# Retiming of the memory-row loads, their square sums, and the broadcast of their reciprocal norms across the first key and score-weight steps

A Trainium2 kernel in raw Bass, reviewed for correctness before it was run.

## The reference

~~~python
import jax, jax.numpy as jnp
from jax import lax
import numpy as np
D_MODEL = 1024
BATCH = 1
SEQ = 1024
DEPTH = 1
CHUNK = 64
N_MEM = 256
EPS = 1e-6
GLA_HEADS = 4
GLA_DK = 64
GLA_DV = 128
GLA_WIDTH = GLA_HEADS * GLA_DV
GLA_KW = GLA_HEADS * GLA_DK
GATE_RANK = 16
GATE_TAU = 16.0
SG_WIDTH = D_MODEL - GLA_WIDTH
SG_GROUPS = 4
SG_GROUP_CH = SG_WIDTH // SG_GROUPS
SG_BLOCK = 128
X_HEADS = 4
X_HEAD_DIM = D_MODEL // X_HEADS
D_FF = -(-8 * D_MODEL // (3 * 256)) * 256
OFF_Q = 0
OFF_K = OFF_Q + GLA_KW
OFF_V = OFF_K + GLA_KW
OFF_G = OFF_V + GLA_WIDTH
OFF_A = OFF_G + GLA_WIDTH
OFF_U = OFF_A + GATE_RANK
OFF_SV = OFF_U + SG_WIDTH
D_IN = OFF_SV + SG_WIDTH
kernel_name = "hybrid_gla_gmlp_memxattn_sandwich"
def rmsnorm(x, g):
    xf = x.astype(jnp.float32)
    y = xf * lax.rsqrt(jnp.mean(xf * xf, axis=-1, keepdims=True) + EPS)
    return (y * g.astype(jnp.float32)).astype(x.dtype)
def layernorm(x, g, b):
    xf = x.astype(jnp.float32)
    mu = jnp.mean(xf, axis=-1, keepdims=True)
    var = jnp.mean(jnp.square(xf - mu), axis=-1, keepdims=True)
    y = (xf - mu) * lax.rsqrt(var + EPS)
    return (y * g.astype(jnp.float32) + b.astype(jnp.float32)).astype(x.dtype)
def gla_mixer(q, k, v, g, a_lr, w_gate_up, b_gate, onorm):
    B, S, _ = q.shape
    nc = S // CHUNK
    qc = q.reshape(B, nc, CHUNK, GLA_HEADS, GLA_DK).astype(jnp.float32) * (GLA_DK ** -0.5)
    kc = k.reshape(B, nc, CHUNK, GLA_HEADS, GLA_DK).astype(jnp.float32)
    vc = v.reshape(B, nc, CHUNK, GLA_HEADS, GLA_DV).astype(jnp.float32)
    loga = jax.nn.log_sigmoid((a_lr @ w_gate_up + b_gate).astype(jnp.float32)) / GATE_TAU
    loga = loga.reshape(B, nc, CHUNK, GLA_HEADS, GLA_DK)
    cum = jnp.cumsum(loga, axis=2)
    cum_end = cum[:, :, -1:]
    k_dec = kc * jnp.exp(cum_end - cum)
    u_c = jnp.einsum('bnchk,bnchv->nbhkv', k_dec, vc)
    a_c = jnp.moveaxis(jnp.exp(cum_end[:, :, 0]), 1, 0)
    def step(state, inp):
        a, u = inp
        state = a[..., None] * state + u
        return state, state
    s0 = jnp.zeros((B, GLA_HEADS, GLA_DK, GLA_DV), jnp.float32)
    _, states = lax.scan(step, s0, (a_c, u_c))
    o = jnp.einsum('bnchk,nbhkv->bnchv', qc, states).reshape(B, S, GLA_HEADS, GLA_DV)
    o = o * lax.rsqrt(jnp.mean(o * o, axis=-1, keepdims=True) + EPS)
    o = o.reshape(B, S, GLA_WIDTH) * onorm.astype(jnp.float32)
    return (o * jax.nn.silu(g.astype(jnp.float32))).astype(q.dtype)
def spatial_gating_mixer(u, sv, ln_g, ln_b, w_s, b_s):
    B, S, _ = u.shape
    nb = S // SG_BLOCK
    u = jax.nn.gelu(u)
    sv = layernorm(jax.nn.gelu(sv), ln_g, ln_b)
    pos = jnp.arange(SG_BLOCK) // CHUNK
    mask = (pos[None, :] <= pos[:, None]).astype(w_s.dtype)
    svb = sv.reshape(B, nb, SG_BLOCK, SG_GROUPS, SG_GROUP_CH)
    z = jnp.einsum('gij,bnjgc->bnigc', w_s * mask, svb) + b_s.T[None, None, :, :, None]
    return u * z.reshape(B, S, SG_WIDTH)
def memory_cross_attention(xn, memn, w_xq, w_xkv, w_xo):
    B, S, _ = xn.shape
    q = (xn @ w_xq).reshape(B, S, X_HEADS, X_HEAD_DIM)
    kv = memn @ w_xkv
    k = kv[..., :D_MODEL].reshape(B, N_MEM, X_HEADS, X_HEAD_DIM)
    v = kv[..., D_MODEL:].reshape(B, N_MEM, X_HEADS, X_HEAD_DIM)
    s = jnp.einsum('bshd,bmhd->bhsm', q, k).astype(jnp.float32) * (X_HEAD_DIM ** -0.5)
    p = jax.nn.softmax(s, axis=-1).astype(v.dtype)
    o = jnp.einsum('bhsm,bmhd->bshd', p, v).reshape(B, S, D_MODEL)
    return o @ w_xo
def swiglu_ffn(xn, w_gu, w_down):
    h = xn @ w_gu
    return (jax.nn.silu(h[..., :D_FF]) * h[..., D_FF:]) @ w_down
def setup_inputs(seed: int = 0) -> dict:
    key = jax.random.key(seed)
    ks = jax.random.split(key, 24)
    L = DEPTH
    def w(k, shape, fan_in):
        return jax.random.normal(k, shape, jnp.float32) * (fan_in ** -0.5)
    def gain(k, shape):
        return 1.0 + 0.02 * jax.random.normal(k, shape, jnp.float32)
    def small(k, shape):
        return 0.02 * jax.random.normal(k, shape, jnp.float32)
    return {
        "x": jax.random.normal(ks[0], (BATCH, SEQ, D_MODEL), jnp.float32),
        "mem": jax.random.normal(ks[1], (BATCH, N_MEM, D_MODEL), jnp.float32),
        "norm_mix_pre": gain(ks[2], (L, D_MODEL)),
        "w_in": w(ks[3], (L, D_MODEL, D_IN), D_MODEL),
        "w_gate_up": w(ks[4], (L, GATE_RANK, GLA_KW), GATE_RANK),
        "b_gate": 0.5 + 0.1 * jax.random.normal(ks[5], (L, GLA_KW), jnp.float32),
        "gla_onorm": gain(ks[6], (L, GLA_WIDTH)),
        "sg_ln_g": gain(ks[7], (L, SG_WIDTH)),
        "sg_ln_b": small(ks[8], (L, SG_WIDTH)),
        "w_spatial": 0.5 * w(ks[9], (L, SG_GROUPS, SG_BLOCK, SG_BLOCK), SG_BLOCK),
        "b_spatial": gain(ks[10], (L, SG_GROUPS, SG_BLOCK)),
        "w_out": w(ks[11], (L, GLA_WIDTH + SG_WIDTH, D_MODEL), GLA_WIDTH + SG_WIDTH),
        "norm_mix_post": gain(ks[12], (L, D_MODEL)),
        "norm_x_pre": gain(ks[13], (L, D_MODEL)),
        "norm_mem": gain(ks[14], (L, D_MODEL)),
        "w_xq": w(ks[15], (L, D_MODEL, D_MODEL), D_MODEL),
        "w_xkv": w(ks[16], (L, D_MODEL, 2 * D_MODEL), D_MODEL),
        "w_xo": w(ks[17], (L, D_MODEL, D_MODEL), D_MODEL),
        "norm_x_post": gain(ks[18], (L, D_MODEL)),
        "norm_ffn_pre": gain(ks[19], (L, D_MODEL)),
        "w_ffn_gu": w(ks[20], (L, D_MODEL, 2 * D_FF), D_MODEL),
        "w_ffn_down": w(ks[21], (L, D_FF, D_MODEL), D_FF),
        "norm_ffn_post": gain(ks[22], (L, D_MODEL)),
    }
def reference(x, mem, norm_mix_pre, w_in, w_gate_up, b_gate, gla_onorm, sg_ln_g, sg_ln_b,
              w_spatial, b_spatial, w_out, norm_mix_post, norm_x_pre, norm_mem, w_xq, w_xkv,
              w_xo, norm_x_post, norm_ffn_pre, w_ffn_gu, w_ffn_down, norm_ffn_post):
    for l in range(DEPTH):
        xn = rmsnorm(x, norm_mix_pre[l])
        h = xn @ w_in[l]
        gla_out = gla_mixer(h[..., OFF_Q:OFF_K], h[..., OFF_K:OFF_V], h[..., OFF_V:OFF_G],
                            h[..., OFF_G:OFF_A], h[..., OFF_A:OFF_U],
                            w_gate_up[l], b_gate[l], gla_onorm[l])
        sg_out = spatial_gating_mixer(h[..., OFF_U:OFF_SV], h[..., OFF_SV:D_IN],
                                      sg_ln_g[l], sg_ln_b[l], w_spatial[l], b_spatial[l])
        mix = jnp.concatenate([gla_out, sg_out], axis=-1) @ w_out[l]
        x = x + rmsnorm(mix, norm_mix_post[l])
        xa = memory_cross_attention(rmsnorm(x, norm_x_pre[l]), rmsnorm(mem, norm_mem[l]),
                                    w_xq[l], w_xkv[l], w_xo[l])
        x = x + rmsnorm(xa, norm_x_post[l])
        f = swiglu_ffn(rmsnorm(x, norm_ffn_pre[l]), w_ffn_gu[l], w_ffn_down[l])
        x = x + rmsnorm(f, norm_ffn_post[l])
    return x
_drawn_inputs = setup_inputs
def setup_inputs(seed=0):
    import zlib
    import numpy as np
    out = dict(_drawn_inputs(seed))
    spreads = {}
    factors = {'gla_onorm': 5.458,
     'sg_ln_g': 8.0,
     'sg_ln_b': 8.0,
     'b_spatial': 5.197,
     'norm_mix_post': 3.613,
     'norm_x_pre': 4.205,
     'norm_mem': 2.992,
     'norm_x_post': 13.821,
     'norm_ffn_pre': 11.247,
     'norm_ffn_post': 22.961}
    for name, (base, spread) in spreads.items():
        noise = np.random.default_rng([zlib.crc32(name.encode()), seed]).standard_normal(out[name].shape)
        drawn = base * np.exp(spread * noise) if base else spread * noise
        out[name] = __import__('jax').numpy.asarray(drawn.astype(out[name].dtype))
    for name, factor in factors.items():
        out[name] = (out[name] * factor).astype(out[name].dtype)
    return out
~~~

## The kernel before

This version passed the check below.

Parts that the change does not touch are left out, as marked.

~~~python
from contextlib import ExitStack
import concourse.bass as bass
from concourse import mybir
F32 = mybir.dt.float32
F32R = mybir.dt.float32r
ACT = mybir.ActivationFunctionType
ALU = mybir.AluOpType
AX = mybir.AxisListType
P = 128
EPS = 1e-6
CHUNK = 64
HEADS = 4
DK, DV = 64, 128
RANK = 16
GATE_TAU = 16.0
MM_BANKS = 3
LAG = 3
RING = 8
def build(nc, x, x_t, mem, mem_t, w_in, w_a, w_gate_up, b_gate, sg_ln_g, sg_ln_b,
          w_spatial, w_out, norm_mix_post, w_xq, w_xkv,
          w_xo, norm_x_post, norm_ffn_pre, w_ffn_gu, w_ffn_down, norm_ffn_post, out):
    _, T, D = x.shape
    NM = mem.shape[1]
    KT, TT, MT = D // P, T // P, NM // P
    CW = 512
    GW = HEADS * DV
    KW = HEADS * DK
    DFF = w_ffn_down.shape[1]
    FT = DFF // P
    FP = FT // 2
    XD = D // HEADS
# ... lines 32 to 34 left out
    s_dram = nc.dram_tensor("score_weights", [8, P, 2 * CW], F32, kind="Internal").ap()
    o_dram = nc.dram_tensor("output_weights", [8, P, 2 * CW], F32, kind="Internal").ap()
    x_dram = nc.dram_tensor("residual", [TT, P, D], F32, kind="Internal").ap()
    h_dram = {name: nc.dram_tensor("hidden_" + name, [FP, P, CW], F32, kind="Internal").ap()
              for name in ("a11", "a12", "a21", "a22", "s1", "s2", "s3", "s4")}
    wd_dram = nc.dram_tensor("down_sums", [FP, P, 4, CW], F32, kind="Internal").ap()
    CHUNKS = [("xk", 0), ("xk", 1), ("xq", 0), ("xq", 1), ("xv", 0), ("xv", 1), ("xo", 0), ("xo", 1),
              ("qk", 0), ("v", 0), ("g", 0), ("sv", 0), ("u", 0), ("wo", 0), ("wo", 1),
              ("s", 0), ("s", 1), ("o", 0), ("o", 1)]
    CNO = {c: n for n, c in enumerate(CHUNKS)}
    SRC = {"xk": (w_xkv, 0), "xv": (w_xkv, 8), "xo": (w_xo, 0), "qk": (w_in, 0), "v": (w_in, 4), "g": (w_in, 8),
           "sv": (w_in, 12), "u": (w_in, 16), "wo": (w_out, 0), "s": (s_dram, 0), "o": (o_dram, 0)}
    NPIECE = 4 * len(CHUNKS)
    NRAW, NRAW_DEEP, DEEP = 3, 7, 20
# ... lines 49 to 56 left out
    NSPLIT = splits(NPIECE - 1)
    WARM = 13
    SEQ = [("p1", 0), ("p2", 0), ("p1", 1), ("p2", 1)]
# ... lines 60 to 65 left out
    PNO = {p: n for n, p in enumerate(SEQ)}
    WD_LAG = 2
    NPROD = len(SEQ)
    T_OF = {"p5": 1, "p7": 2, "p6": 3, "p4": 4}
    DOWN = ["p1", "p2", "p6", "p5", "p7", "p3", "p4"]
    A_OF = {"p1": "a11", "p2": "a12", "p6": "s2", "p5": "s1", "p7": "s3", "p3": "s4", "p4": "a22"}
    B_OF = {"p5": 0, "p7": 1, "p4": 2, "p6": 3}
    PAIRS = len(DOWN) * FP
    def pair_in_ring(m):
        return m < PAIRS - FP
    ORDER = []
# ... lines 77 to 81 left out
    POS = {m: n for n, m in enumerate(ORDER)}
    STEPS = []
# ... lines 84 to 94 left out
    SNO = {s: n for n, s in enumerate(STEPS)}
    def chunk_of(s):
        return CNO[("qk", 0)] if s[0] in ("q", "k") else CNO[(s[0], s[1])]
    FIRST = {chunk_of(s): n for n, s in reversed(list(enumerate(STEPS)))}
    LAST = {chunk_of(s): n for n, s in enumerate(STEPS)}
# ... lines 100 to 103 left out
    TR_AT = {n: [] for n in range(len(STEPS) + LAG)}
# ... lines 105 to 109 left out
    XT_AT = dict(zip((12, 15, 25, 26, 27, 28, 30, 32), (0, 1, 6, 7, 2, 3, 4, 5)))
    XT_NO = {k: n for n, k in enumerate(XT_AT.values())}
    XT_BEFORE = dict(zip((10, 12, 14, 16, 18, 20, 22, 24), XT_AT.values()))
    X_SQUARE = {24: (0,), 26: (1,), 48: (2,), 49: (3, 4), 50: (5, 6), 51: (7,)}
    TRS = [g for n in sorted(TR_AT) for g in TR_AT[n]]
    TRNO = {g: n for n, g in enumerate(TRS)}
    TR_PAIR = [0 if kind == "mix" else (i + 1) % 2 if kind == "xn3" else (n + 1) % 2 for n, (kind, i) in enumerate(TRS)]
    SPLIT_AT = {n: [] for n in range(len(STEPS))}
# ... lines 118 to 129 left out
    JOBS = [("mem", 0), ("mem", 1)] + [("x", t) for t in range(TT)]
# ... lines 131 to 135 left out
    JNO = {j: n for n, j in enumerate(JOBS)}
# ... lines 137 to 143 left out
    XHS = [(n, t) for n in ("xn2", "xn3") for t in range(TT)]
    XHNO = {g: n for n, g in enumerate(XHS)}
    ctx = ExitStack()
    with ctx:
        base = (nc.sbuf_base + 63) // 64 * 64
        K = 1024
        at = {}
        pos = base
        for name, size in (("columns", 128), ("act_hi", 32 * K), ("act_lo", 32 * K), ("w_hi", 32 * K), ("w_lo", 32 * K),
                           ("raw", 12 * K), ("resid", 32 * K), ("half", 16 * K), ("tok", 8 * K),
                           ("gain", 4 * K), ("spare", 2 * K), ("small", 0)):
            at[name] = pos
# ... lines 156 to 184 left out
        raw_a = place("raw_a", [P, KT, RANK], F32, at["half"])
        tok = place("tok", [P, 2, D], F32, at["tok"])
        state = place("state", [P, 2, 2, 2, P], F32, at["tok"])
        aT = place("aT", [P, T], F32, at["tok"] + 4 * K)
        gain = place("gain", [P, D], F32, at["gain"])
        spare = place("spare", [P, CW], F32, at["spare"])
# ... lines 191 to 201 left out
        VECTORS = [("mem", KT), ("mix", KT), ("x", KT), ("gla", HEADS), ("bsp", HEADS)]
        NVEC = sum(w for _, w in VECTORS)
# ... lines 204 to 218 left out
        rstd = little("rstd", [P, 4, 4])
        mem_rstd, x_rstd, x_eps = little("mem_rstd", [P, MT]), little("x_rstd", [P, TT]), little("x_eps", [P, TT])
        bn = little("bn", [P, 6])
        mv = little("mv", [P, 2, 2])
        top = little("top", [P, 2, 2])
        den = little("den", [P, 2, 2])
        wraw = [[place("wraw0", [P, 2, CW], F32, at["raw"]), place("wraw1", [P, 2, CW], F32, at["raw"] + 4 * K)],
                [place("wraw2", [P, 2, CW], F32, at["resid"] + 16 * K), place("wraw3", [P, 2, CW], F32, at["tok"])]]
        gain_pre = place("gain_pre", [P, D], F32, at["raw"] + 8 * K)
        t2 = [place(f"t2_{i}", [P, CW], F32, at["gain"] + 2 * i * K) for i in range(2)]
# ... lines 229 to 235 left out
        s2b, s4b, r11, r21 = (ffn[:, i, :] for i in (1, 2, 3, 6))
        wdh = [place("wd0", [P, 2, CW], F32, at["tok"] + 4 * K), ffn[:, 4:6, :]]
        wd = [wdh[i // 2][:, i % 2, :] for i in range(4)]
        wraw.append([wdh[1], wdh[0]])
        pair3 = place("pair3", [P, 2, CW], F32, at["tok"] + 4 * K)
        pairs = [v[:, :, :] for v in (wraw[0][0], wraw[0][1], wraw[1][1], pair3)]
        last_hi = [place("last_hi0", [P, 8, 2, CW], F32R, at["act_hi"]),
# ... lines 243 to 282 left out
        ps = ctx.enter_context(nc.psum_tensor("ps", [P, 8, CW], F32))
        Z, TR, U, O = 3, 4, 6, 7
        SUF = TR
# ... lines 286 to 301 left out
        XX, YY = (4, 5, 2, 3), (0, 1, 6, 7)
        def sem(name):
            return ctx.enter_context(nc.semaphore(name))
# ... lines 305 to 307 left out
        gains_landed = sem("gains_landed")
        tok_landed = [sem(f"tok_landed{i}") for i in range(2)]
        x_back = [sem(f"x_back{i}") for i in range(TT)]
        stored, out_stored = [sem(f"stored{i}") for i in range(9)], sem("out_stored")
# ... lines 312 to 367 left out
        def tr_source(g):
# ... lines 369 to 371 left out
            elif kind == "probs":
                return [half[:, i, h * P:(h + 1) * P] for h in range(4)] + \
                       [tok[:, i % 2, h * P:(h + 1) * P] for h in range(4)]
            else:
                v = tok[:, i % 2, :]
            return [v[:, k * P:(k + 1) * P] for k in range(KT)]
        def tr_target(g, b, hi):
# ... lines 379 to 681 left out
        def _(act):
            own = [0]
            def link(ins):
                own[0] += 1
                ins.then_inc(act_own, 1)
                act.wait_ge(act_own, own[0])
            memd = mem[0].rearrange("(t p) d -> t p d", p=P)
            xd = x[0].rearrange("(t p) d -> t p d", p=P)
            JUNK = ps[:, Z, :]
# ... lines 691 to 704 left out
            def in_square(g):
                kind, t = g
                act.wait_ge(tok_landed[t % 2], 16 * (1 if kind == "mem" else t // 2 + 2))
                square(g, [tok[:, t % 2, 0:CW], tok[:, t % 2, CW:D]])
                if kind == "mem" or t + 2 < TT:
                    u = t if kind == "mem" else t + 2
                    act.dma_start(tok[:, t % 2, :], xd[u]).then_inc(tok_landed[t % 2], 16)
            def tr_evac(g):
                n = TRNO[g]
# ... lines 714 to 750 left out
            def evac(n):
# ... lines 752 to 756 left out
                elif kind == "xo":
# ... lines 758 to 763 left out
                    nc.scalar.activation(stage_of(m), bank(n), ACT.Copy,
                                         scale=mem_rstd[:, t % MT:t % MT + 1]).then_inc(free_act, 1)
                elif kind == "k":
                    act.wait_ge(mm_done, n + 1)
# ... lines 768 to 819 left out
                elif kind == "s":
                    act.wait_ge(top_ready, 8 * b + t + 1)
                    dst = half[:, t, :] if b == 0 else tok[:, t % 2, 0:CW]
                    if b == 1 and t >= 2:
                        act.wait_ge(tr_done, TRNO["probs", t - 2] + 1)
# ... lines 825 to 858 left out
                act.wait_ge(resid_ready, TT + (4 if t < 7 else 8))
                nc.scalar.activation(sums12_hi[:, t - 4, 0:4, :], resid[:, t, 0:CW].rearrange("p (a n) -> p a n", a=4),
                                     ACT.Copy).then_inc(s1_hi, 1)
            def sum2_in(t):
                act.wait_ge(s2_sum, t - 3)
                nc.scalar.activation(sums12_hi[:, t - 4, 4:8, :], resid[:, t, CW:D].rearrange("p (a n) -> p a n", a=4),
                                     ACT.Copy).then_inc(s2_hi, 1)
            def sum34_in(t):
                cols = slice((t - 4) * P, (t - 3) * P)
                act.wait_ge(s4_sum, t - 3)
                act.wait_ge(mm_done, len(STEPS))
                nc.scalar.activation(sums34_hi[:, :, cols], resid[:, t - 4, :].rearrange("p (a n) -> p a n", a=8),
                                     ACT.Copy).then_inc(s34_hi, 1)
            def gu_evac(n):
                kind, i = SEQ[n]
                act.wait_ge(prod, n + 1)
                if kind == "p1":
                    if i >= 2:
                        act.wait_ge(h0_done, i - 1)
                    nc.scalar.activation(p1b[i % 2], ps[:, x_bank(i), :], ACT.Copy).then_inc(p1_done, 1)
                elif kind == "p5":
                    if i < 3:
                        act.wait_ge(s2_ready, 4)
                    else:
                        act.wait_ge(p5_stored[i % 3], 16 * (i // 3))
                    if i - 3 >= FP:
                        act.wait_ge(pool_sums, 3 * (i - 3 - FP) + 2)
                    nc.scalar.activation(p5b[i % 3], ps[:, y_bank(i), :], ACT.Copy).then_inc(p5_done, 1)
                elif kind == "p6":
                    if i >= 2:
                        act.wait_ge(u2_stored[i % 2], 16 * (i // 2))
                    if i - 2 >= FP:
                        act.wait_ge(pool_sums, 3 * (i - 2 - FP) + 3)
                    nc.scalar.activation(u2b[i % 2], ps[:, x_bank(i), :], ACT.Copy).then_inc(u2_done, 1)
                    act.wait_ge(g0_done, i + 1)
                    nc.scalar.activation(p1b[i % 2], p1b[i % 2], ACT.Silu).then_inc(silu0_done, 1)
                elif kind == "p4":
                    if i >= 2:
                        act.wait_ge(h1_done, i - 1)
                    nc.scalar.activation(g1b[i % 2], ps[:, x_bank(i), :], ACT.Silu).then_inc(silu1_done, 1)
            def dn_copy(kind):
                act.wait_ge(prod, NPROD + FP * (DOWN.index(kind) + 1))
                banks, c = {"p1": (XX, c11), "p6": (XX, c12), "p5": (YY, c22)}[kind]
                for h in range(2):
                    b = banks[2 * h]
                    nc.scalar.activation(c[h], ps[:, b:b + 2, :], ACT.Copy).then_inc(c_part[kind], 1)
            def xt_split(k):
                act.wait_ge(xt_landed[k], 16)
                if k < 2:
                    act.wait_ge(mem_lo, KT)
                elif k < 6:
                    act.wait_ge(lo_split, splits(DEEP - 1))
                else:
                    for no in range(3, 6):
                        act.wait_ge(stored[no], 16 * stage_uses(no, 16))
                nc.scalar.activation(act_hi[:, k, :], xT_raw[:, k, :], ACT.Copy,
                                     scale=pre["mix"][:, k:k + 1]).then_inc(xt_hi, 1)
            nc.scalar.preload_act_table_set("natural_log_exp_and_others")
            for h in range(2):
                act.wait_ge(mem_landed[h], 16)
                for k in ((0, 1), (4, 5, 6, 7))[h]:
                    nc.scalar.activation(memT_hi[:, k, :], mem_raw(k), ACT.Copy,
                                         scale=pre["mem"][:, k:k + 1]).then_inc(mem_hi, 1)
                split(h)
            for t in range(MT):
                act.dma_start(tok[:, t, :], memd[t]).then_inc(tok_landed[t], 16)
            split(2)
            split(3)
            for n in range(len(STEPS)):
                kv = n > 0 and STEPS[n - 1][0] in ("xk", "xv")
                new = n > 0 and STEPS[n - 1][:2] in (("wo", 1), ("o", 1))
                if kv or new:
                    evac(n - 1)
                for g in TR_AT[n]:
                    tr_evac(g)
                if n > 0 and not kv and not new:
                    evac(n - 1)
                for p in SPLIT_AT[n]:
                    split(p)
                if n == SNO["o", 1, 0]:
                    nc.scalar.preload_act_table_set("silu_and_others")
                if n == len(STEPS) - 1:
                    ring_in(0)
                    ring_in(1)
                if n in XT_AT:
                    xt_split(XT_AT[n])
                if n == 3:
                    in_square(("mem", 0))
                    in_square(("mem", 1))
                for t in X_SQUARE.get(n, ()):
                    in_square(("x", t))
                if new:
                    new_tile(STEPS[n - 1][0], STEPS[n - 1][2])
                for kind, t in TR_AT[n]:
                    if kind == "xn3" and t >= 4:
                        sum1_in(t)
                        sum2_in(t)
            tr_evac(("xn3", 6))
            evac(len(STEPS) - 1)
            ring_in(2)
            ring_in(3)
            sum1_in(6)
            sum2_in(6)
            new_tile("o", 7)
            ring_in(4)
            for t in (4, 5, 6):
                sum34_in(t)
            tr_evac(("xn3", 7))
            ring_in(5)
            gu_evac(0)
            sum2_in(7)
            ring_in(6)
            gu_evac(2)
            ring_in(7)
            sum34_in(7)
            for n in range(NPROD):
                if n == 3:
                    gu_evac(4)
                    gu_evac(5)
                elif n == 5:
                    gu_evac(6)
                elif n not in (0, 2, 4, 6):
                    gu_evac(n)
                if n + RING < NPROD:
                    ring_in(n + RING)
                elif (n + RING - NPROD) % 2:
                    pair_in((n + RING - NPROD) // 2)
            for m in range(PAIRS):
                kind = DOWN[m // FP]
                if m % FP == FP - 1 and kind in ("p1", "p6", "p5"):
                    dn_copy(kind)
                if m + 4 in POS and pair_in_ring(m + 4):
                    n = POS[m + 4]
                    pair_in(n)
                    if n + 1 < PAIRS and not pair_in_ring(ORDER[n + 1]):
                        pair_in(n + 1)
            for t in range(TT):
                h, j = divmod(t, 4)
                if h == 0:
                    act.wait_ge(c_part["p2"], 2)
                    act.wait_ge(c_part["p3"], 2)
                    square(("ffn_y", t), [c11[j // 2][:, j % 2, :], c12[j // 2][:, j % 2, :]], p1b[0])
                if t == 3:
                    act.wait_ge(c_part["p7"], 2)
                    for u in range(4):
                        nc.scalar.activation(p1b[1], c22[u // 2][:, u % 2, :], ACT.Square, scale=D ** -0.5,
                                             accum_out=ssh[:, 4 + u:5 + u]).then_inc(c22_squared, 1)
                        act.wait_ge(c22_squared, u + 1)
                if h:
                    act.wait_ge(c21_done, j + 1)
                    square(("ffn_y", t), [ps[:, XX[j], :]], p1b[0])
        @block.vector
        def _(dve):
# ... lines 1012 to 1016 left out
            def xh(g):
# ... lines 1018 to 1026 left out
                if kind == "xn3":
                    dve.wait_ge(pre_landed, 16)
                    nc.vector.scalar_tensor_tensor(out=tok[:, t % 2, :], in0=src, scalar=r, in1=gain_pre[:, :],
                                                   op0=ALU.mult, op1=ALU.mult).then_inc(xh_ready, 1)
                    return
                nc.vector.tensor_scalar(tok[:, t % 2, :], src, r, None, ALU.mult).then_inc(xh_ready, 1)
            def tr_evac(g):
                n = TRNO[g]
# ... lines 1035 to 1107 left out
            def evac(n):
# ... lines 1109 to 1196 left out
                elif kind == "s":
# ... lines 1198 to 1204 left out
                    def probs():
                        dve.wait_ge(free_act, free_count(n, "act"))
                        link(nc.vector.reciprocal(den[:, t % 2, :], den[:, t % 2, :]))
                        dst = half[:, t, :] if b == 0 else tok[:, t % 2, 0:CW]
                        for h in range(2):
                            v = dst[:, h * NM:(h + 1) * NM]
# ... lines 1211 to 1293 left out
                elif kind == "p4":
                    dve.wait_ge(up1_done, i + 1)
                    dve.wait_ge(silu1_done, i + 1)
                    nc.vector.tensor_tensor(p5b[i % 3], p5b[i % 3], g1b[i % 2], ALU.mult).then_inc(h1_done, 1)
            def wd_sum(k, s):
                if s == 0:
                    dve.wait_ge(wd_landed, 32 * (k + 1))
                    nc.vector.tensor_tensor(wd[0], wd[1], wd[0], ALU.subtract).then_inc(wd_summed, 1)
                    nc.vector.tensor_tensor(wd[1], wd[3], wd[1], ALU.subtract).then_inc(wd_summed, 1)
                    return
                dve.wait_ge(wd_summed, 4 * k + 2)
                nc.vector.tensor_tensor(wd[3], wd[3], wd[0], ALU.subtract).then_inc(wd_summed, 1)
                dve.wait_ge(wd_summed, 4 * k + 3)
                nc.vector.tensor_tensor(wd[2], wd[2], wd[3], ALU.subtract).then_inc(wd_summed, 1)
            def dn_add(kind):
                dve.wait_ge(prod, NPROD + FP * (DOWN.index(kind) + 1))
                before, banks, c = {"p2": ("p1", YY, c11), "p7": ("p5", XX, c22), "p3": ("p6", YY, c12)}[kind]
                for h in range(2):
                    b = banks[2 * h]
                    dve.wait_ge(c_part[before], h + 1)
                    nc.vector.tensor_tensor(c[h], ps[:, b:b + 2, :], c[h], ALU.add).then_inc(c_part[kind], 1)
            def xt_split(k):
                dve.wait_ge(xt_hi, XT_NO[k] + 1)
                nc.vector.scalar_tensor_tensor(out=act_lo[:, k, :], in0=xT_raw[:, k, :],
                                               scalar=pre["mix"][:, k:k + 1], in1=act_hi[:, k, :].bitcast(F32),
                                               op0=ALU.mult, op1=ALU.subtract).then_inc(xt_lo, 1)
            dve.wait_ge(mem_landed[0], 16)
            for k in (2, 3):
                nc.vector.tensor_scalar(memT_hi[:, k, :], mem_raw(k), pre["mem"][:, k:k + 1], None,
                                        ALU.mult).then_inc(mem_hi_dve, 1)
            for h in range(2):
                dve.wait_ge(mem_landed[h], 16)
                for k in range(4 * h, 4 * h + 4):
                    wait_mem_hi(dve, k)
                    nc.vector.scalar_tensor_tensor(out=memT_lo[:, k, :], in0=mem_raw(k),
                                                   scalar=pre["mem"][:, k:k + 1], in1=memT_hi[:, k, :].bitcast(F32),
                                                   op0=ALU.mult, op1=ALU.subtract).then_inc(mem_lo, 1)
                split(h)
            split(2)
            split(3)
            for n in range(len(STEPS)):
                if STEPS[n][0] == "g":
                    scan(STEPS[n][2])
                if n >= 2 and STEPS[n - 2][:2] in (("wo", 1), ("o", 1)):
                    xh(("xn2" if STEPS[n - 2][0] == "wo" else "xn3", STEPS[n - 2][2]))
                kv = n > 0 and STEPS[n - 1][0] in ("xk", "xv")
                new = n > 0 and STEPS[n - 1][:2] in (("wo", 1), ("o", 1))
                then = evac(n - 1) if kv or new else None
                if new:
                    then()
                    then = None
                for g in TR_AT[n]:
                    tr_evac(g)
                if n > 0 and not kv and not new:
                    then = evac(n - 1)
                for p in SPLIT_AT[n]:
                    split(p)
                if n == len(STEPS) - 1:
                    ring_out(0)
                    ring_out(1)
                    gu_sum1(0)
                    gu_sum3(0)
                if n in XT_AT:
                    xt_split(XT_AT[n])
                if n == 5:
                    dve.wait_ge(consts, 1)
                    dve.wait_ge(rstd_ready, JNO["mem", 1] + 1)
                    for t in range(MT):
                        nc.vector.tensor_scalar(mem_cols[:, t, :], ident[:, :], 0.0, mem_rstd[:, t:t + 1],
                                                ALU.mult, ALU.add).then_inc(mem_cols_ready, 1)
                if n == 8:
                    dve.wait_ge(mem_rows_turned, 1)
                    for h in range(2):
                        nc.vector.tensor_copy(mem_rows[:, h * NM:(h + 1) * NM],
                                              ps[:, TR, 0:NM]).then_inc(mem_rows_ready, 1)
                if STEPS[n] == ("xo", 1, 7):
                    dve.wait_ge(ws_landed, 16)
                    nc.vector.memset(wsT[CHUNK:P, :, 0:CHUNK], 0.0).then_inc(ws_ready, 1)
                if STEPS[n] == ("q", 0, 2):
                    dve.wait_ge(part_landed, 16)
                    dve.wait_ge(mm_done, SNO["q", 0, 1] + 1)
                    link(nc.vector.tensor_copy(wa_hi, raw_a[:, :, :]))
                    nc.vector.tensor_tensor(wa_lo, raw_a[:, :, :], wa_hi.bitcast(F32),
                                            ALU.subtract).then_inc(wa_ready, 1)
                if then:
                    then()
                for kind, t in TR_AT[n]:
                    if kind == "xn3" and t >= 4:
                        sum1_out(t)
                        sum2_out(t)
            tr_evac(("xn3", 6))
            ring_out(2)
            ring_out(3)
            sum1_out(6)
            sum2_out(6)
            xh(("xn3", 7))
            gu_sum2(0)
            ring_out(4)
            sum34_out(4)
            tr_evac(("xn3", 7))
            sum2_out(7)
            ring_out(6)
            gu_sum3(1)
            gu_sum2(1)
            ring_out(7)
            for t in (5, 6, 7):
                sum34_out(t)
            ring_out(8)
            gu_sum4(0)
            gu_sum4(1)
            for n in range(NPROD):
                if n != PNO["p7", 0]:
                    gu_add(n)
                k = SEQ[n][1] - int(SEQ[n][0] == "p7") - WD_LAG
                if SEQ[n][0] in ("p4", "p7") and k in range(FP):
                    wd_sum(k, int(SEQ[n][0] == "p7"))
                e = n + RING
                if e < NPROD:
                    if e > 8:
                        ring_out(e)
                    if SEQ[e] == ("p1", 2):
                        gu_add(PNO["p7", 0])
                    if SEQ[e][0] == "p1":
                        gu_sum1(SEQ[e][1])
                        gu_sum3(SEQ[e][1])
                        gu_sum2(SEQ[e][1])
                    elif SEQ[e][0] == "p2":
                        gu_sum4(SEQ[e][1])
                elif (e - NPROD) % 2:
# ... lines 1423 to 1460 left out
        def _(pe):
# ... lines 1462 to 1524 left out
                for k in range(4):
                    if n == 0:
                        wait_mem_hi(pe, k)
                    nc.tensor.matmul(dst, w_hi[:, 0, k, fs], memT_hi[:, k, :], start=k == 0, stop=False)
                for k in range(4):
                    if n == 0:
                        pe.wait_ge(mem_lo, k + 1)
                    nc.tensor.matmul(dst, w_hi[:, 0, k, fs], memT_lo[:, k, :], start=False, stop=False)
                for k in range(4, KT):
                    if n == 0:
                        wait_mem_hi(pe, k)
                    nc.tensor.matmul(dst, w_hi[:, 0, k, fs], memT_hi[:, k, :], start=False, stop=False)
                pe.wait_ge(lo_split, splits(t))
                for k in range(KT):
                    nc.tensor.matmul(dst, w_lo[:, 0, k, fs], memT_hi[:, k, :], start=False, stop=False)
                for k in range(4, KT):
                    if n == 0:
                        pe.wait_ge(mem_lo, k + 1)
                    ins = nc.tensor.matmul(dst, w_hi[:, 0, k, fs], memT_lo[:, k, :], start=False, stop=k == KT - 1)
                ins.then_inc(mm_done, 1)
            for n, (kind, b, t) in enumerate(STEPS):
                c = chunk_of(STEPS[n])
                s = c % 2
                for g in TR_AT[n]:
                    transposes(g)
                if kind == "v":
                    pe.wait_ge(loga_ready, t + 1)
                    if t:
                        pe.wait_ge(suf_read, t)
                    lg = resid[:, t, 0:KW]
                    nc.tensor.matmul(ps[:, SUF, 0:KW], later[:, :], lg, start=True, stop=True)
                    for pr in range(2):
                        ins = nc.tensor.matmul(ps[:, SUF, KW + 2 * pr:KW + 2 * pr + 2],
                                               resid[:, t, pr * P:(pr + 1) * P], inchunk[:, :], start=True, stop=True)
                    ins.then_inc(suf_done, 1)
                if kind == "g" or (kind, t) == ("sv", 0):
                    if kind == "sv" or t:
                        o = t - 1 if kind == "g" else TT - 1
                        pe.wait_ge(state_ready, o + 1)
                        if o:
                            pe.wait_ge(gla_ready, o)
                        else:
                            pe.wait_ge(suf_read, TT)
                        for pr in range(2):
                            for cc, h in ((0, 2 * pr), (0, 2 * pr + 1), (1, 2 * pr), (1, 2 * pr + 1)):
                                hp = slice(DK * (h % 2), DK * (h % 2) + DK)
                                cs = CW + KW + P * pr + CHUNK * cc
                                ins = nc.tensor.matmul(o_psum(slice(CHUNK * cc, CHUNK * (cc + 1)), h),
                                                       resid[hp, o, cs:cs + CHUNK],
                                                       state[hp, o % 2, cc, h // 2, :], start=True, stop=True)
                        ins.then_inc(o_done, 1)
                if kind == "g":
                    pe.wait_ge(kdec_ready, t + 1)
                    pe.wait_ge(free_act, free_count(SNO["v", 0, t], "act"))
                    if t:
                        pe.wait_ge(state_ready, t)
                    for pr in range(2):
                        for cc, h in ((0, 2 * pr), (0, 2 * pr + 1), (1, 2 * pr), (1, 2 * pr + 1)):
                            cp = slice(CHUNK * cc, CHUNK * (cc + 1))
                            hp = slice(DK * (h % 2), DK * (h % 2) + DK)
                            ins = nc.tensor.matmul(kv_psum(hp, cc, h // 2),
                                                   resid[cp, t, CW + h * DK:CW + (h + 1) * DK],
                                                   half[cp, t, h * DV:(h + 1) * DV], start=True, stop=True)
                    ins.then_inc(u_done, 1)
                if n == 7:
                    pe.wait_ge(mem_cols_ready, MT)
                    for i in range(MT):
                        ins = nc.tensor.transpose(ps[:, TR, i * P:(i + 1) * P], mem_cols[:, i, :], ident[:, :])
                    ins.then_inc(mem_rows_turned, 1)
                if kind == "u":
                    if t == 0:
                        pe.wait_ge(ws_ready, 1)
                    pe.wait_ge(ln_ready, t + 1)
                    if t == 0:
                        pe.wait_ge(gla_ready, TT)
                    elif t >= 2:
                        pe.wait_ge(mix_ready, t - 1)
                    for h in range(HEADS):
                        ins = nc.tensor.matmul(sg_psum(t, h), wsT[:, h, :],
                                               half[:, t, h * P:(h + 1) * P], start=True, stop=True)
                    ins.then_inc(sg_done, 1)
                wait_free(pe, n)
                if c == 0:
                    first_keys(n, t)
                elif kind in ("xk", "xv"):
                    for k in range(KT):
                        if t == 0 and k % 2 == 0:
                            pe.wait_ge(lo_split, splits(4 * c + k // 2))
                        fs = slice(t * P, (t + 1) * P)
                        ins = three(bank(n, NM), (w_hi[:, s, k, fs], w_lo[:, s, k, fs]),
                                    (memT_hi[:, k, :], memT_lo[:, k, :]), k == 0, k == KT - 1)
                    ins.then_inc(mm_done, 1)
                elif kind == "xq":
                    if t == 0:
                        pe.wait_ge(lo_split, splits(4 * c + 3))
                        pe.wait_ge(free_dve, free_count(SNO["xk", b, 3], "dve"))
                    qv = [w[:, s, :, :].rearrange("p k n -> p (k n)").rearrange("p (f d) -> p f d", f=4)
                          for w in (w_hi, w_lo)]
                    for h in range(2):
                        for f in range(2):
                            fo = 2 * h + f
                            ins = three(bank(n)[:, h * NM:(h + 1) * NM],
                                        tuple(v[:, fo, t * P:(t + 1) * P] for v in qv),
                                        (kv_hi[:, 4 * b + fo, :], kv_lo[:, 4 * b + fo, :]), f == 0, f == 1)
                    ins.then_inc(mm_done, 1)
                elif kind == "xo":
                    h, m = divmod(t, MT)
                    if m == 0 and b == 0:
                        pe.wait_ge(free_dve, free_count(SNO["xv", h // 2, 2 * (h % 2) + 1], "dve"))
                    for f in range(2):
                        k = 2 * h + f
                        if t % 2 == 0 and f == 0:
                            pe.wait_ge(lo_split, splits(4 * c + h))
                        ins = three(bank(n), tuple(v[:, KT + k, m * P:(m + 1) * P] for v in (kv_hi, kv_lo)),
                                    (w_hi[:, s, k, :], w_lo[:, s, k, :]), f == 0, f == 1)
                    ins.then_inc(mm_done, 1)
                elif kind == "q":
                    pair, hf = 1 - t // 2, t % 2
                    if t == 0:
                        pe.wait_ge(xt_lo, KT)
                    for k in range(KT):
                        if t == 0 and k % 2 == 0:
                            pe.wait_ge(lo_split, splits(4 * c + k // 2))
                        qs, ts = slice(pair * P, (pair + 1) * P), slice(hf * CW, (hf + 1) * CW)
                        ins = three(bank(n), (w_hi[:, s, k, qs], w_lo[:, s, k, qs]),
                                    (act_hi[:, k, ts], act_lo[:, k, ts]), k == 0, k == KT - 1)
                    ins.then_inc(mm_done, 1)
                elif kind == "k":
                    if t == 0:
# ... lines 1654 to 1751 left out
_INS = ["x", "x_t", "mem", "mem_t", "w_in", "w_a", "w_gate_up", "b_gate", "sg_ln_g", "sg_ln_b",
        "w_spatial", "w_out", "norm_mix_post", "w_xq", "w_xkv",
        "w_xo", "norm_x_post", "norm_ffn_pre", "w_ffn_gu", "w_ffn_down", "norm_ffn_post"]
def kernel(**inputs):
# ... lines 1756 to 1775 left out
    for name in _INS:
# ... lines 1777 to 1784 left out
        args.append(nc.dram_tensor(f"in_{name}", a.shape, _mybir.dt.from_np(a.dtype), kind="ExternalInput").ap())
    shape = inputs["x"].shape
    args.append(nc.dram_tensor("out_y", shape, _mybir.dt.float32, kind="ExternalOutput").ap())
# ... lines 1788 to 1791 left out
~~~

## The change

The raw memory rows are needed only for their RMS statistics, which first scale results in the score-weight steps. The change therefore takes their two loads out of the prologue, where they compete with weight loads, and issues them at steps 1 and 2. The later stages of that chain move with them: ACT squares at step 5, DVE builds `mem_cols` at step 7, and PE transposes at step 8. DVE still copies the result into `mem_rows` at step 8, before the first consumer.

~~~diff
--- before.py
+++ after.py
@@ -919,10 +919,8 @@
                 for k in ((0, 1), (4, 5, 6, 7))[h]:
                     nc.scalar.activation(memT_hi[:, k, :], mem_raw(k), ACT.Copy,
                                          scale=pre["mem"][:, k:k + 1]).then_inc(mem_hi, 1)
                 split(h)
-            for t in range(MT):
-                act.dma_start(tok[:, t, :], memd[t]).then_inc(tok_landed[t], 16)
             split(2)
             split(3)
             for n in range(len(STEPS)):
                 kv = n > 0 and STEPS[n - 1][0] in ("xk", "xv")
@@ -941,9 +939,11 @@
                     ring_in(0)
                     ring_in(1)
                 if n in XT_AT:
                     xt_split(XT_AT[n])
-                if n == 3:
+                if n in (1, 2):
+                    act.dma_start(tok[:, n - 1, :], memd[n - 1]).then_inc(tok_landed[n - 1], 16)
+                if n == 5:
                     in_square(("mem", 0))
                     in_square(("mem", 1))
                 for t in X_SQUARE.get(n, ()):
                     in_square(("x", t))
@@ -1354,9 +1354,9 @@
                     gu_sum1(0)
                     gu_sum3(0)
                 if n in XT_AT:
                     xt_split(XT_AT[n])
-                if n == 5:
+                if n == 7:
                     dve.wait_ge(consts, 1)
                     dve.wait_ge(rstd_ready, JNO["mem", 1] + 1)
                     for t in range(MT):
                         nc.vector.tensor_scalar(mem_cols[:, t, :], ident[:, :], 0.0, mem_rstd[:, t:t + 1],
@@ -1585,9 +1585,9 @@
                             ins = nc.tensor.matmul(kv_psum(hp, cc, h // 2),
                                                    resid[cp, t, CW + h * DK:CW + (h + 1) * DK],
                                                    half[cp, t, h * DV:(h + 1) * DV], start=True, stop=True)
                     ins.then_inc(u_done, 1)
-                if n == 7:
+                if n == 8:
                     pe.wait_ge(mem_cols_ready, MT)
                     for i in range(MT):
                         ins = nc.tensor.transpose(ps[:, TR, i * P:(i + 1) * P], mem_cols[:, i, :], ident[:, :])
                     ins.then_inc(mem_rows_turned, 1)
~~~

## The check

The check is the build for the chip, then a run in the instruction-level simulator with its race detector on. The run must end, and the outputs must be finite and agree with the reference within bounds. The ways it can end:

A. it passes
B. a data race: two accesses to the same memory (SBUF, PSUM or DRAM) that nothing orders, a PSUM bank conflict among them
C. a semaphore race: a wait that different increments can meet, or an increment or clear that is not ordered with a wait and can change what the wait sees
D. deadlock or hang: instructions wait on each other for ever, whether the build finds the cycle, the simulator stops, or the run times out
E. NaN or inf turns up in an output or on the way
F. wrong values: finite, but they differ from the reference by more than the check allows
G. a read of memory that was never written or still holds another tile's data, or an access out of bounds
H. the build refuses the kernel: no space, an operand or instruction that the hardware rules do not allow, or a check of the builder such as low-precision accumulation
I. the chip stops the program with an error

## The review, before the run

**Step numbering.** `CHUNKS` starts with xk 0, xk 1, xq 0. The matmul slices give four steps per xk chunk, so steps 0–3 are xk 0, steps 4–7 are xk 1, and step 8 is the first xq step. Its evacuation runs at loop index 9.

**Deadlock, the first risk.** The chain is as follows:
- ACT n=1,2 issues the loads.
- ACT n=5 squares.
- The `rstd_ready` producer runs.
- DVE n=7 writes `mem_cols`.
- PE n=8 transposes.
- DVE n=8 copies.

ACT reaches n=5 after `evac(4)`, which needs PE only through step 4. DVE reaches its new wait after `evac(6)`, which needs PE through step 6.

At most the `then()` of step 6 can be deferred behind that wait. With `MM_BANKS = 3`, the bank of step 6 is next wanted at step 9. PE step 7 wants the bank of step 4, which DVE finished at n=5. PE can therefore finish step 7 and stop at `pe.wait_ge(mem_cols_ready, MT)` while DVE completes `mem_cols`.

At n=8 DVE runs `evac(7)`, which needs step 7. PE issues that step before the transposes. DVE then waits for `mem_rows_turned`. The PE transposes come before `wait_free(pe, 8)` and before the xq waits on `lo_split` and `free_dve`, so they need nothing from DVE n=8. No cycle appears.

Splits at n≤7 can at most need a w slot last read by step 7. PE reaches that step without the new wait.

**Load counts.** `n in (1, 2)` gives tiles 0 and 1, which matches MT = 256/128 = 2. Each `tok_landed[t]` receives 16, and `in_square` waits for 16. It then issues the x load, which brings the count to 32. `in_square(("x", 0))` and `("x", 1)` wait for 16·(0+2) = 32. Later tiles keep their counts. Both loads precede the wait in ACT program order.

**The tok buffer.** Previously tok held mem rows until n=3 and then x tiles 0 and 1 until n=24 and 26. Now mem rows stay until n=5. No visible user touches tok between those points. `state`, `aT`, `wraw3` and the probabilities come much later. The square-then-reload order in `in_square` is unchanged.

**PSUM.** `JUNK` is bank 3 and the transposes write bank 4. The matmul ring appears to be banks 0–2. Moving squares from n=3 to n=5 and transposes from n=7 to n=8 meets no other visible user. DVE reads bank 4 after `mem_rows_turned`. Each transpose writes its own 128 columns with fp32 data, and nothing accumulates.

**Consumer of `mem_rows`.** The copy stays at DVE n=8, before `evac(8)` at n=9, and the two `mem_rows_ready` increments remain. `mem_rstd` itself is read on ACT at the xo steps, far later.

**SBUF aliasing of `mem_cols`, the place of least trust.** Its placement is not shown. It is now written at n=7 rather than n=5, and PE reads it before `mm_done` 9 rather than before `mm_done` 8. A later owner guarded only by `mm_done` ≥ 8 would now race.

The visible candidates do not do this. An xq staging write follows `mm_done` 9. On DVE, `xt_split(0)` is at n=12, behind `evac(11)`. A gain load guarded by `mem_rows_turned` would also stay ordered.

**Hidden rstd producer.** Its position in its own program could matter if ACT n=4 or 5, or PE steps 4–7, needed later work from that engine. The job order mem 0, mem 1, x is kept, and no visible wait suggests such a need.

**Numerics, shapes and legality.** The same instructions run on the same operands, and only their positions move. The ACT queue already issued these same DMAs.

Chances: A 85, B 6, C 1, D 5, E 0.5, F 1, G 1, H 0.3, I 0.2.

Forecast: A.

## The result

The version passed the check.

## An earlier try

An earlier version of this change deadlocked:

~~~text
DeadlockException: Deadlock detected!
simulate(): machine quiescent with 44 timeline(s) still parked — deadlock:
  core 0 I-160: parked on SemWait { wait: SyncWait { sync_type: semaphore, id: 158, ant_name: Some("lo_split"), wait_mode: sem_ge_imm, wait_value: Some(15), wait_reg: None }, receive_overhead_ns: 0 }
  core 0 I-1711: parked on SemWait { wait: SyncWait { sync_type: semaphore, id: 166, ant_name: Some("mm_done"), wait_mode: sem_ge_imm, wait_value: Some(16), wait_reg: None }, receive_overhead_ns: 8 }
  core 0 I-1713: parked on DeviceAcquire { device: Engine { engine: Activation, component: WAIT_STAGE }, role: OTHER, parts: DeviceParts { mask: 65535, mode: 0 } }
  core 0 I-3903: parked on SemWait { wait: SyncWait { sync_type: semaphore, id: 144, ant_name: Some("mem_rows_ready"), wait_mode: sem_ge_imm, wait_value: Some(2), wait_reg: None }, receive_overhead_ns: 7 }
  core 0 I-3905: parked on DeviceAcquire { device: Engine { engine: DVE, component: WAIT_STAGE }, role: OTHER, parts: DeviceParts { mask: 65535, mode: 0 } }
  core 0 I-3906: parked on DeviceAcquire { device: Engine { engine: DVE, component: WAIT_STAGE }, role: OTHER, parts: DeviceParts { mask: 65535, mode: 0 } }
[cut]
~~~

From that version to this one:

~~~diff
--- before.py
+++ after.py
@@ -1355,19 +1355,19 @@
                     gu_sum3(0)
                 if n in XT_AT:
                     xt_split(XT_AT[n])
                 if n == 7:
                     dve.wait_ge(consts, 1)
                     dve.wait_ge(rstd_ready, JNO["mem", 1] + 1)
                     for t in range(MT):
                         nc.vector.tensor_scalar(mem_cols[:, t, :], ident[:, :], 0.0, mem_rstd[:, t:t + 1],
                                                 ALU.mult, ALU.add).then_inc(mem_cols_ready, 1)
-                if n == 9:
+                if n == 8:
                     dve.wait_ge(mem_rows_turned, 1)
                     for h in range(2):
                         nc.vector.tensor_copy(mem_rows[:, h * NM:(h + 1) * NM],
                                               ps[:, TR, 0:NM]).then_inc(mem_rows_ready, 1)
                 if STEPS[n] == ("xo", 1, 7):
                     dve.wait_ge(ws_landed, 16)
                     nc.vector.memset(wsT[CHUNK:P, :, 0:CHUNK], 0.0).then_inc(ws_ready, 1)
                 if STEPS[n] == ("q", 0, 2):
                     dve.wait_ge(part_landed, 16)
~~~

## Which parts matter

Each of these was run through the same check:

- the change without its part at lines 923 to 924 (from `for t in range(MT):`) of the kernel before: failed with a data race ("RaceCondition: Single-core race (core 0) / WRITE(tok_64) without proper synchronization with prior op WRITE(tok_64) that updates tok_landed0 to 16, but this WRITE only waited on tok_landed0 >= 0. Both are SDMA packets (numbered per (queue, engine) ring, over the whole run, in the order their producers registered them): prior is packets on HWDGE queue of Activation (qActDynamicHW) engines 0,1,2,3,4,5,6,7,8,9,10,11,12,13,14,15 (#0 on engine 0); current is packets on HWDGE queue of Activation (qActDynamicHW) engines 0,1,2,3,4,5,6,7,8,9,10,11,12,13,14,15 (#2")
- the change without its part at lines 945 to 945 (from `if n == 3:`) of the kernel before: deadlocked ("DeadlockException: Deadlock detected! / simulate(): machine quiescent with 54 timeline(s) still parked — deadlock: /   core 0 I-147: parked on SemWait { wait: SyncWait { sync_type: semaphore, id: 158, ant_name: Some("lo_split"), wait_mode: sem_ge_imm, wait_value: Some(9), wait_reg: None }, receive_overhead_ns: 0 }")
- the change without its part at lines 1358 to 1358 (from `if n == 5:`) of the kernel before: passed the check

## Why

**The copy into `mem_rows` has no spare trip.** Taking four steps per key chunk from the `P`-wide slices of a 512-wide chunk, steps 0–7 are xk and step 8 is the first xq step. On DVE, step 8 is evacuated in trip n=9 by `then = evac(n - 1)`, and that line stands before the `mem_rows` block of the same trip.

The earlier try had this block at `if n == 9:`. In code order the waiter, inside the evacuation, came first. The holder, the two copies with `.then_inc(mem_rows_ready, 1)`, came after it on the same engine.

The report fits: I-3903 is parked on `mem_rows_ready` with `wait_value: Some(2)`, and I-3905 and I-3906 are parked behind it at DVE's WAIT_STAGE. The wait itself is in lines left out. Moving the block to n=8, the only difference between the two versions, made the check pass.

**The n=8 wait can be met.** In DVE trip 8, `evac(7)` needs PE through step 7. The block then waits with `dve.wait_ge(mem_rows_turned, 1)`.

On PE, step 7 precedes trip 8, and the transposes stand before `wait_free(pe, n)` of step 8. Their visible wait is `pe.wait_ge(mem_cols_ready, MT)`, which DVE satisfied in trip 7. So PE needs nothing that stands behind DVE's wait.

Writing `mem_cols` at n=9 would break this. DVE would wait at n=8 for transposes that wait for its own later writes (counted from the code, not run).

**The `mem_cols` build tolerates its place.** With the hunk at line 1358 left out, DVE builds at n=5, and the check passed. The move from 5 to 7 is therefore not what makes the kernel correct. At either trip, ACT reaches its n=5 squares after `evac(4)`, ahead of what the builder waits for.

**Each memory row tile is loaded exactly once.** `if n in (1, 2):` gives tiles 0 and 1, which is MT = 2. Each load adds 16 to its own `tok_landed[t]`, and `in_square` waits for 16 on `("mem", t)`. `in_square` then starts the x load into the same half, which raises the count to 32, the value that `("x", 0)` and `("x", 1)` wait for.

Two runs bound this:
- With the prologue loads kept as well, two writes to the same half had nothing to order them. The tool reported a write that "only waited on tok_landed0 >= 0".
- With the hunk at line 945 left out, nothing issued the loads. `in_square` at n=3 would wait for 16 on a semaphore whose remaining visible increments all stand after that wait in ACT order. That run deadlocked. Its printed line shows only a `lo_split` wait, so the root comes from the code.

**PSUM.** The transposes and the copy use bank `TR` = 4. The squares' `JUNK` is bank `Z` = 3. `mem_rows_turned` orders PE's writes before DVE's reads, and the race detector reported nothing.

**Not settled.**
- The PE move from n=7 to n=8 was not run apart from the rest. By the visible lines, n=7 would also work, since DVE's `evac(6)` needs PE only through step 6; the splits of DVE's trip 7 also stand before the `mem_cols` block, and their waits are in lines left out.
- The `rstd_ready` producer and the placement of `mem_cols` are in lines left out; for these the passing runs are the only support.
- No timing is shown, so whether the retiming helps is open.

## On a chip

No run on a chip is shown. The load order should carry over, because each `tok_landed[t]` has one transfer in flight at a time and is waited on for its full count, which the Trainium skill's page "DMA: Bandwidth & Descriptors" gives as the only value that means all data has landed. What the later loads do to speed rests on nothing shown.

## The review in hindsight

The forecast was right. The deciding steps were "The PE transposes come before `wait_free(pe, 8)`", which rules out a cycle between PE and DVE at n=8, and "The copy stays at DVE n=8, before `evac(8)` at n=9".

The second is the exact point on which the earlier try failed. With the copy at n=9, the evacuation of step 8 stood before the increments it needed. The review placed both correctly, but gave that order one short paragraph and did not say that one trip later would deadlock.

It gave the least trust to the placement of `mem_cols`, which is in lines left out. No run pointed there.

Its count of the loads, one per half with 16 and then 32, agrees with the two runs that broke that count in either direction.

## What to carry to other kernels

When a producer is moved later in a software-pipelined loop, write down for each engine the order inside one trip. A block placed after the evacuation call cannot feed a wait that the call itself issues on the same engine (a part deferred past the block, like `then()` here, is a separate case); here one trip too late was a deadlock. When a load is moved, check that the old issue is removed and the new one is present: both together were a data race, and having neither, with the squares left at n=3, was a deadlock. A part of such a change may not be needed for correctness at all, as the run without the `mem_cols` move showed.
